# A change to a kernel

A Trainium2 kernel in raw Bass. Each change is traced through the code before it is run; then its result is given, and at the end why.

## The inputs

From the reference program:

~~~python
D_MODEL = 1024
BATCH = 1
SEQ = 512
DEPTH = 2
CHUNK = 64
Q_BLOCK = 128
N_MIXERS = 2
HEAD_DIM = 128
N_MEM = 256
MEM_HEADS = 4
MEM_WIDTH = MEM_HEADS * HEAD_DIM
MIX_WIDTH = 2 * D_MODEL
CONV_WIDTH = MIX_WIDTH - MEM_WIDTH
CONV_KERNEL = 31
ATT_HEADS = (MIX_WIDTH - MEM_WIDTH) // HEAD_DIM
ATT_WIDTH = ATT_HEADS * HEAD_DIM
IDX_HEADS = 8
IDX_DIM = 64
TOPK_MAX = 256
ALPHA = (2 * DEPTH) ** 0.25
BETA = (8 * DEPTH) ** -0.25
LN_EPS = 1e-5
NEG = -1e30
A_SIZES = (2 * CONV_WIDTH, MEM_WIDTH, MIX_WIDTH)
B_SIZES = (ATT_WIDTH, HEAD_DIM, HEAD_DIM, IDX_HEADS * IDX_DIM, IDX_DIM, IDX_HEADS, MEM_WIDTH, MIX_WIDTH)
A_IN = sum(A_SIZES)
B_IN = sum(B_SIZES)
DEPTH_2 = 1
GRID_W = 64
ATT_HEADS_2 = 8
ATT_KV_HEADS = 2
ATT_HEAD_DIM = 64
ATT_WIDTH_2 = ATT_HEADS_2 * ATT_HEAD_DIM
ATT_KV_WIDTH = ATT_KV_HEADS * ATT_HEAD_DIM
ROPE_THETA = 10000.0
HG_HEADS = 4
HG_DK = 128
HG_DV = 128
HG_WIDTH_K = HG_HEADS * HG_DK
HG_WIDTH_V = HG_HEADS * HG_DV
HG_CHUNK = 64
N_BRANCH = 2
def setup_inputs(seed=0):
    out = dict(first_inputs(seed))
    for name, value in second_inputs(seed + 1).items():
        if name != "x":
            out[name + "_2"] = value
    return out
def setup_inputs(seed=0):
    import zlib
    import numpy as np
    out = dict(_drawn_inputs(seed))
    spreads = {}
    factors = {'mem_ln_g': 8.0,
     'mem_ln_b': 6.698,
     'a_conv_b': 5.754,
     'a_ln_g': 3.393,
     'a_ln_b': 7.342,
     'b_w_mkv': 3.029,
     'b_post_b': 2.682,
     'norm_mix_2': 3.671,
     'q_norm_2': 8.0,
     'k_norm_2': 8.0,
     'hg_lb_raw_2': 6.561,
     'hg_out_norm_2': 16.009,
     'norm_ffn_2': 22.392,
     'norm_ple_2': 64.0}
    for name, (base, spread) in spreads.items():
        noise = np.random.default_rng([zlib.crc32(name.encode()), seed]).standard_normal(out[name].shape)
        drawn = base * np.exp(spread * noise) if base else spread * noise
        out[name] = __import__('jax').numpy.asarray(drawn.astype(out[name].dtype))
    for name, factor in factors.items():
        out[name] = (out[name] * factor).astype(out[name].dtype)
    return out
~~~

## The kernel

This version passes the check below. Parts that the changes do not touch are left out, as marked.

~~~python
from contextlib import ExitStack
import numpy as np
import concourse.bass as bass
from concourse import mybir
F32 = mybir.dt.float32
U32 = mybir.dt.uint32
U8 = mybir.dt.uint8
ALU = mybir.AluOpType
ACT = mybir.ActivationFunctionType
AX = mybir.AxisListType
ds = bass.ds
P = 128
T = 512
NB = T // P
D = 1024
KD = D // P
# ... lines 17 to 29 left out
NEG = -1e30
TAKEN = -3e38
HG_HEADS = 4
LEVELS = 7
ROPE_HEADS = 10
QKV = 768
PEER_HEADS = 8
PEER_K = 16
GATHERED = 2
UNITS = GATHERED * PEER_HEADS // 2
UNIT_ROWS = 2 * PEER_K
ROWS = GATHERED * PEER_HEADS * PEER_K
EARLY_ROWS = 48
EARLY_RING = 3
ROW_RING = 4
LAG = 8
HELD = 32
# ... lines 47 to 54 stand in the diff
SLOTS = {}
POS = {}
def _number(table, stages):
    at = 0
    for name, n in stages:
        table[name] = at
        at += n
    table["end"] = at
_number(SLOTS, [("u", 6), ("mkv_a", 2), ("qm_a", 1), ("gate_a", 4), ("mkv_bk", 1), ("out_a", 4), ("mkv_bv", 1),
                ("bfm", 4), ("bspec", 1), ("qm_b", 1), ("gate_b", 4), ("out_b", 4),
                ("aq", 1), ("akv", 1), ("hq", 1), ("hff", 1), ("hfb", 1), ("hg", 1), ("hi", 1),
                ("gate_c", 4), ("up", 2), ("wq", 6), ("ple", 2)])
_number(POS, [("u", 24), ("memT", 8), ("mkv_a", 6), ("qm_a", 4),
              ("mkv_bk", 4), ("out_a", 8), ("mkv_bv", 2), ("xT_a", 8),
              ("bfm", 16), ("bspec", 4), ("vT", 1), ("index", 24), ("qm_b", 4), ("gate_b", 4),
              ("out_b", 8), ("xT_c", 8),
              ("aq", 4), ("akv", 4), ("hq", 4), ("hff", 4), ("hfb", 4), ("hg", 4),
              ("qT", 4), ("kT", 2), ("gqa", 12), ("gate_c", 12),
              ("mT0", 2), ("mT1", 2), ("xT_f0", 2), ("xT_f1", 2), ("wq0a", 6), ("mT2", 2), ("wq1a", 6), ("mT3", 2),
              ("wq2a", 6), ("wq3a", 6), ("xT_f2", 2), ("xT_f3", 2), ("wq0b", 6), ("wq1b", 6), ("wq2b", 6), ("wq3b", 6)])
FM = {}
_number(FM, [("mem_g", 8), ("mem_b", 8), ("conv_b", 12), ("ln_g", 12), ("ln_b", 12),
             ("conv_w", CONV_T * TAPS), ("mix_g", 8), ("ple_g", 8), ("ffn_g", 8), ("lb0", 8), ("lb1", 8)])
CC = {}
_number(CC, [("ident", P), ("dist", 896), ("adm", P), ("slope", HEADS_B), ("cos", 128), ("sin", 128), ("iota", P), ("eps", 1)])
def quads_by(g):
    return max(0, min(64, (g - QUAD_FROM + 1) * 64 // (TILES - QUAD_FROM - 1)))
def quads_of(g):
    return range(quads_by(g - 1), quads_by(g)) if 0 <= g < TILES else range(0)
# ... lines 84 to 97 stand in the diff
    at = (r - EARLY_ROWS) % ROW_RING
    return EARLY_RING + at, (r - EARLY_ROWS) // ROW_RING + 1 + (EARLY_ROWS // EARLY_RING if at < EARLY_RING else 0)
def row_before(r):
    if r < EARLY_ROWS:
        return r - EARLY_RING if r >= EARLY_RING else None
    return r - ROW_RING if r >= EARLY_ROWS + ROW_RING else EARLY_ROWS - 1
def weighed_by(g):
    return 34 + 2 * g if g < 3 else rows_by(g - 3 if g < 60 else g) - LAG
def route_quota(g):
    first, second = min(1.0, (g + 1) / (PICKED_2 - 1)), max(0.0, min(1.0, (g + 1 - PICKED_2) / (PICKED_3 - PICKED_2 - 1)))
    return int(ROUTE_STEPS * (2 + 5 * first + 5 * second))
ROUTE_STEPS = 35
def routed_by_row(r):
    first, due = rows_by(TILES - 1), UNITS // 2 * UNIT_ROWS - 4
    steps = ROUTE_STEPS + 1
    return 12 * ROUTE_STEPS + 6 + (steps * (r - first + 1) // (due - first) if r < due
# ... lines 114 to 147 left out
def program(nc, x, xT, mem, wstream, fmvec, rows, norm_rows, consts, levels, subkeys, pT, proj, peer_u, peer_v,
            experts, out):
    with ExitStack() as ctx:
        def sb(name, shape, dt=F32):
            return ctx.enter_context(nc.sbuf_tensor(name, shape, dt))
        def sem(name):
            return ctx.enter_context(nc.semaphore(name))
        base = -(-nc.sbuf_base // 64) * 64
        sb("ARENA", [P, ARENA // 4 + 16])
        def at(name, shape, kib, dt=F32, more=0):
            return nc.alloc_sbuf_tensor_at(name, shape, dt, offset=base + 1024 * kib + more)
        X = at("X", [P, NB, D], 0)
        XT = at("XT", [P, KD, T], 16)
        W = at("W", [P, 2, 4096], 32)
        G = at("G", [P, 16 * T], 64)
        Y = at("Y", [P, 16 * T], 96)
        H = at("H", [P, 18 * T], 128)
        QC = at("QC", [P, 2, T], 164)
        PR = at("PR", [P, 2, T], 168)
        MK = at("MK", [P, 2, 2048], 172)
# ... lines 168 to 174 stand in the diff
        IT = at("IT", [P, 3, 2 * P], 160)
        ROW_U = ([at(f"EARLY_U{i}", [P, D], kib) for i, kib in enumerate((164, 168, 64))]
                 + [at(f"ROW_U{i}", [P, D], kib) for i, kib in enumerate((180, 184, 164, 168))])
        ROW_V = ([at(f"EARLY_V{i}", [P, D], kib) for i, kib in enumerate((68, 72, 76))]
                 + [at(f"ROW_V{i}", [P, D], kib) for i, kib in enumerate((188, 192, 172, 176))])
        XN = at("XN", [P, GATHERED, D], 196)
        HOT = at("HOT", [P, 1024], 204)
        CAND = at("CAND", [P, 512], 204)
        TOPV = at("TOPV", [P, 64], 208)
        TOPI = at("TOPI", [P, 64], 208, U32, 256)
        TOPF = at("TOPF", [P, 64], 208, F32, 512)
        BESTI = at("BESTI", [P, 32], 208, U32, 768)
        PARTI = at("PARTI", [P, 64], 208, U32, 896)
        PARTF = at("PARTF", [P, 64], 208, F32, 1152)
        UNIT_PK = at("UNIT_PK", [P, 64], 208, F32, 1408)
        UNIT_BG = at("UNIT_BG", [P, 32], 208, F32, 1664)
# ... lines 191 to 207 left out
        ps = [ctx.enter_context(nc.psum_tensor(f"ps{i}", [P, T], F32)) for i in range(8)]
        ident = C[:, 0:P]
        mem_tm = G[:, 0:2 * D]
        memT = H[:, 13 * T:13 * T + KD * N_MEM]
        RES = H[:, 0:NB * D]
# ... lines 213 to 275 left out
        UP_BANK, BUILD_BANK, IT_BANK = (ps[0], ps[1]), (ps[2], ps[3], ps[5]), ps[4]
# ... lines 277 to 312 left out
        bank_full = sem("bank_full")
# ... lines 314 to 378 left out
        hg_std = sem("hg_std")
        hg_normed = sem("hg_normed")
        hg_oT_full = sem("hg_oT_full")
        hg_y = sem("hg_y")
        gates_ready = sem("gates_ready")
        up_gated = sem("up_gated")
        tail_full = sem("tail_full")
        tail_free = sem("tail_free")
        loaded_out = [sem("loaded_out0"), sem("loaded_out1")]
        x_sum = sem("x_sum")
        f_root = sem("f_root")
        f_scale = sem("f_scale")
        h_ready = sem("h_ready")
        rows_gained = sem("rows_gained")
        sk_ready = sem("sk_ready")
        scores_out = sem("scores_out")
# ... lines 395 to 400 stand in the diff
        unit_gates = sem("unit_gates")
        u_loaded = [sem(f"u_loaded{k}") for k in range(ROW_RING)]
        v_loaded = [sem(f"v_loaded{k}") for k in range(ROW_RING)]
        u_loaded, v_loaded = u_loaded[0:EARLY_RING] + u_loaded, v_loaded[0:EARLY_RING] + v_loaded
        dots = sem("dots")
        acted = sem("acted")
        weights = sem("weights")
        v_added = sem("v_added")
        soft_in = sem("soft_in")
        soft_exp = sem("soft_exp")
        picked = sem("picked")
        it_full = sem("it_full")
        it_copied = sem("it_copied")
        quad_hot = sem("quad_hot")
        quad_scaled = sem("quad_scaled")
        built = sem("built")
# ... lines 417 to 441 left out
        class Chain:
            def __init__(self, eng, name, semaphore):
                self.eng, self.name, self.sem, self.n, self.off = eng, name, semaphore, 0, 0
            def count(self, ins):
                self.n += 1
                ins.then_inc(self.sem, 1)
                return self.n
            def after(self, n):
                if isinstance(self.off, int):
                    self.eng.wait_ge(self.sem, n)
                else:
                    hold(self.eng, self.name, self.sem, self.off + n)
            def link(self, ins):
                self.after(self.count(ins))
            def loop(self, times, per, body):
                base = self.n
                with self.eng.Fori(0, times) as i:
                    self.off = i * per
                    body(i)
# ... lines 461 to 466 stand in the diff
        def _(sp):
            for k in range(KD):
                sp.dma_start(XT[:, k, :], xT[k * P:(k + 1) * P, :]).then_inc(first_loaded[k], 16)
                sp.dma_start(W[:, 0, k * T:(k + 1) * T], wstream[0][:, k * T:(k + 1) * T]
                             ).then_inc(first_loaded[k] if k < KD - 1 else slot_loaded[0], 16)
            sp.dma_start(mem_tm.rearrange("p (b d) -> p b d", b=2),
                         mem.rearrange("(b p) d -> p b d", p=P)).then_inc(loaded_mem, 16)
            sp.dma_start(W[:, 1, :], wstream[1]).then_inc(slot_loaded[1], 16)
            sp.dma_start(V[:, :], fmvec).then_inc(loaded_const, 16)
            sp.dma_start(C[:, :], consts).then_inc(loaded_const, 16)
            sp.dma_start(HROWN[:, :], norm_rows[640:768].partition_broadcast(P)).then_inc(loaded_const, 16)
            sp.dma_start(X[:, :, :], x.rearrange("(b p) d -> p b d", p=P)).then_inc(loaded_x, 16)
            n = SLOTS["ple"]
            with sp.Fori(1, n // 2) as i:
                for s in range(2):
                    sp.wait_ge(slot_used, i * 2 + s - 1)
                    sp.dma_start(W[:, s, :], wstream[ds(i * 2 + s, 1)].rearrange("a p n -> (a p) n")
# ... lines 484 to 489 stand in the diff
            for m in range(2 * TILES):
                if m == 2:
                    sp.wait_ge(x_spilled, 16)
                if m >= STREAM_RING:
                    last = m - STREAM_RING
                    if last < TILES:
                        sp.wait_ge(a_full, last + 1)
                    else:
                        sp.wait_ge(v_used, last + 1 - TILES)
                sp.dma_start(STREAM[m % STREAM_RING][:, :], experts[m]).then_inc(streamed[m % STREAM_RING], 16)
            for i, b in enumerate(PLE_ORDER):
                for half in range(2):
                    cols = slice(half * T, (half + 1) * T)
                    sp.wait_ge(y_ready, 2 * i + half + 1)
                    sp.dma_start(out[0, b * P:(b + 1) * P, cols], xb(b)[:, cols]).then_inc(stored, 16)
            sp.wait_ge(stored, 16 * 2 * NB)
        @block.tensor
        def _(pe):
# ... lines 508 to 513 left out
            def project_fm(w, pos0, j, i_pos, rhs, tiles=4, between=None):
                w = w.rearrange("p (k n) -> p k n", k=KD)
                for m in range(tiles):
# ... lines 517 to 523 left out
                    mm.then_inc(bank_full, 1)
# ... lines 525 to 538 left out
            def mem_values(s, pos0):
                w = slot(s, 0).rearrange("p (k n) -> p k n", k=KD)
                for b in range(2):
# ... lines 542 to 546 left out
                    mm.then_inc(bank_full, 1)
                used()
            def transposes(pos, parts):
# ... lines 550 to 552 left out
                mm.then_inc(bank_full, 1)
# ... lines 554 to 570 left out
            def att_steps(stage, fill):
# ... lines 572 to 575 left out
                for t in range(len(tiles) + 4):
                    g = base + t
                    if t < len(tiles):
                        kind, h, b, n = tiles[t]
                        if t >= 2:
                            pe.wait_ge(at_exp if tiles[t - 2][0] == "mem" else at_max, g - 1)
                        q = yt(12 + h) if kind == "mem" else ht(h)
                        keys = kT[:, h * N_MEM:(h + 1) * N_MEM] if kind == "mem" else H[:, 12 * T:12 * T + n]
# ... lines 584 to 598 left out
                    if 0 <= t - 4 < len(tiles):
                        g = base + t - 4
                        kind, h, b, n = tiles[t - 4]
# ... lines 602 to 605 left out
                        for k in range(n // P):
                            v = vm[:, k * T + h * P:k * T + (h + 1) * P] if kind == "mem" else VT[:, k, :]
# ... lines 608 to 614 left out
            def out_projection(name):
                with pe.Fori(0, 2) as i:
                    for j in range(2):
                        w = slot(SLOTS[name], j, i).rearrange("p (k n) -> p k n", k=KD)
                        for b in range(NB):
# ... lines 620 to 627 left out
                            if j == 1:
                                mm.then_inc(bank_full, 1)
# ... lines 630 to 638 left out
            for k in range(KD):
# ... lines 640 to 642 left out
                for m in range(4):
                    mm = pe.matmul(ring(POS["u"] + m)[:, :], w[:, k, m * P:(m + 1) * P], XT[:, k, :],
                                   start=(k == 0), stop=(k == KD - 1))
                    if k == KD - 1:
                        mm.then_inc(bank_full, 1)
# ... lines 648 to 655 left out
            for k in range(KD):
                transposes(POS["memT"] + k, [mem_tm[:, b * D + k * P:b * D + (k + 1) * P] for b in range(2)])
# ... lines 658 to 711 left out
            for m in range(3):
# ... lines 713 to 716 left out
                mm.then_inc(bank_full, 1)
# ... lines 718 to 724 left out
            mm.then_inc(bank_full, 1)
# ... lines 726 to 729 left out
            for b in range(1, NB):
                for h in range(IDX_HEADS):
                    r = 64 * (h % 2)
                    bank(pos)
                    pe.matmul(ps[pos % 4][:, 0:(b + 1) * P],
                              H[r:r + 64, (14 + h // 2) * T + b * P:(14 + h // 2) * T + (b + 1) * P],
                              QC[r:r + 64, 1, 0:(b + 1) * P],
                              start=True, stop=True).then_inc(bank_full, 1)
# ... lines 738 to 748 left out
            def normed_transposes(name, src, ready, count):
                pe.wait_ge(ready, count)
                for k in range(KD):
                    transposes(POS[name] + k, [src[:, b * D + k * P:b * D + (k + 1) * P] for b in range(NB)])
            def stage_tm(name, i=None, slots=1, n=T):
                for j in range(slots):
                    w = slot(SLOTS[name], j, i).rearrange("p (k n) -> p k n", k=KD)
                    for b in range(NB):
# ... lines 757 to 761 left out
                        mm.then_inc(bank_full, 1)
# ... lines 763 to 778 left out
            def gqa_fill():
                for j in range(8):
# ... lines 781 to 784 left out
                    for k in range(KD):
                        mm = pe.matmul(ring(pos)[:, :], XT[:, k, b * P:(b + 1) * P], w[:, k, :],
                                       start=(k == 0), stop=(k == KD - 1))
                        if k == KD - 1:
                            mm.then_inc(bank_full, 1)
# ... lines 790 to 808 left out
            def gqa_outputs(half):
# ... lines 810 to 819 left out
                mm.then_inc(bank_full if half % 2 else gqa_half, 1)
# ... lines 821 to 841 left out
            def hgate_fill():
                for j in range(HGATES):
# ... lines 844 to 846 left out
                    for k in range(KD):
                        mm = pe.matmul(ring(pos)[:, :], XT[:, k, b * P:(b + 1) * P], w[:, k, :],
                                       start=(k == 0), stop=(k == KD - 1))
                        if k == KD - 1:
                            mm.then_inc(bank_full, 1)
# ... lines 852 to 943 left out
            def block_transposes(name, src, b):
                for half in range(2):
                    transposes(POS[f"{name}{b}"] + half,
                               [src[:, b * D + (4 * half + k) * P:b * D + (4 * half + k + 1) * P] for k in range(4)])
# ... lines 948 to 951 left out
            def xT_f(b):
                if b < GATHERED:
                    pe.wait_ge(rows_gained, b + 1)
                    block_transposes("xT_f", XN[:, :, :].rearrange("p b d -> p (b d)"), b)
# ... lines 956 to 958 left out
            def queries(name, q, blocks):
# ... lines 960 to 967 left out
                for n, b in enumerate(blocks):
# ... lines 969 to 973 left out
                    mm.then_inc(bank_full, 1)
# ... lines 975 to 1002 left out
            def tile_products(g):
                u = STREAM[g % STREAM_RING][:, :].rearrange("p (k e) -> p k e", k=KD)
                pe.wait_ge(streamed[g % STREAM_RING], 16 * (g // STREAM_RING + 1))
                if g >= 2:
                    pe.wait_ge(gelu_done, g - 1)
                for k in range(KD):
                    mm = pe.matmul(UP_BANK[g % 2][:, 0:256], u[:, k, :], XTD[:, k, :], start=(k == 0), stop=(k == KD - 1))
                mm.then_inc(a_full, 1)
            def picks_transposed(b):
                pe.wait_ge(picked, b - 1)
                if b == 3:
                    pe.wait_ge(it_copied, 1)
                for i, src in enumerate((PK[:, 0:P], PK[:, P:2 * P], BG[:, :])):
                    mm = pe.transpose(IT_BANK[:, i * P:(i + 1) * P], src, ident)
                mm.then_inc(it_full, 1)
            def build_quad(q):
                pe.wait_ge(quad_scaled, q + 1)
# ... lines 1020 to 1027 stand in the diff
                pe.wait_ge(streamed[m % STREAM_RING], 16 * (m // STREAM_RING + 1))
                for b in range(2):
                    for n in range(2):
                        mm = pe.matmul(acc(b, n)[:, :], GD[:, i * 256 + b * P:i * 256 + (b + 1) * P],
                                       STREAM[m % STREAM_RING][:, n * T:(n + 1) * T], start=(i == 0), stop=(i == TILES - 1),
                                       skip_group_check=True)
                        if i == TILES - 1:
                            mm.then_inc(acc_full, 1)
                if i < TILES - 1:
                    mm.then_inc(v_used, 1)
            def ple_transposes(i):
                b = PLE_ORDER[i]
                if i in (1, 3):
                    pe.wait_ge(y_ready, 2 if i == 1 else 4)
                for half in range(2):
                    pe.wait_ge(x_out[b], half + 1)
                    for k in range(4):
# ... lines 1045 to 1054 left out
                    mm = pe.matmul(ps[PLE_S[i][n]][:, :], PLE_X[i % 2][:, k * P:(k + 1) * P], w[:, k, :],
                                   start=(k == 0), stop=(k == KD - 1))
                mm.then_inc(ple_full, 1)
            def ple_proj(i):
                b = PLE_ORDER[i]
                w = PROJ.rearrange("p (k n) -> p k n", k=2)
                pe.wait_ge(loaded_proj, 32)
                if i == 3:
                    pe.wait_ge(ple_gate_ready, 6)
                for n in range(2):
                    for k in range(2):
                        mm = pe.matmul(ps[PLE_J[i][n]][:, :], PLE_P[:, k, b * P:(b + 1) * P], w[:, k, n * T:(n + 1) * T],
                                       start=(k == 0), stop=(k == 1))
                    mm.then_inc(ple_proj_full, 1)
            pe.wait_ge(tail_free, made)
            tile_products(0)
            for g in range(TILES):
                if g + 1 < TILES:
                    tile_products(g + 1)
                for b in (2, 3):
                    if g == (PICKED_2, PICKED_3)[b - 2] + TURNED:
                        picks_transposed(b)
                for q in quads_of(g):
                    build_quad(q)
            pe.wait_ge(quad_gated, 64)
            pe.wait_ge(tile_gated, sum(gated(g) > 0 for g in range(TILES)))
            pe.wait_ge(it_copied, 2)
            for i in range(TILES):
                tile_sums(i)
                if i == 96:
                    ple_transposes(0)
                if i in (102, 103):
                    ple_gates(0, i - 102)
                if i == 105:
                    ple_proj(0)
            ple_transposes(1)
            ple_transposes(2)
            for i in (1, 2):
                ple_gates(i, 0)
                ple_gates(i, 1)
# ... lines 1095 to 1100 left out
        def _(act):
# ... lines 1102 to 1104 left out
            def drain(pos, emit, i=None, per=0):
                if i is None:
                    act.wait_ge(bank_full, pos + 1)
                else:
                    hold(act, "act", bank_full, i * per + pos + 1)
                emit(ring(pos)).then_inc(bank_free, 1)
            def copy_to(dst, n=T):
                return lambda b: act.activation(dst, b[:, 0:n], ACT.Copy)
# ... lines 1113 to 1127 left out
            def att_steps(stage):
                tiles, base = (ATT_A, 0) if stage == "a" else (ATT_B, len(ATT_A))
                for t in range(len(tiles) + 5):
                    if t < len(tiles):
                        g = base + t
                        kind, h, b, n = tiles[t]
# ... lines 1134 to 1137 left out
                        act.activation(p, S_BANK[g % 2][:, 0:n] if kind == "mem" else p, ACT.Exp,
                                       bias=NM[:, g % 4:g % 4 + 1], scale=SCALE128 if kind == "mem" else 1.0,
                                       accum_out=SM[:, g % 4:g % 4 + 1]).then_inc(at_exp, 1)
                    if 0 <= t - 3 < len(tiles):
# ... lines 1142 to 1145 left out
                        act.activation(pT_copy(stage, g)[:, 0:n], pT_bank(g)[:, 0:n], ACT.Copy
# ... lines 1147 to 1150 left out
            def out_projection(name, n, roots=1):
                for half in range(2):
                    for b in range(NB):
                        drain(POS[name] + 4 * half + b, copy_to(RES[:, b * D + half * T:b * D + (half + 1) * T]))
# ... lines 1155 to 1167 left out
            with act.Fori(0, 3) as i:
                for j in range(4):
                    drain(POS["u"] + j, lambda b: act.activation(hrow(i * 4 + j, TAPS - 1, T), b[:, :], ACT.Copy),
# ... lines 1171 to 1185 left out
            def parts_copied(parts, n):
# ... lines 1187 to 1189 left out
                act.activation(MU[:, 1, :], parts[:, :], ACT.Copy).then_inc(ln_part_copied, 1)
                act.wait_ge(ln_full, n)
            parts_copied(MEAN_PARTS, 1)
            act.activation(MU[:, 0, :], MEAN_BANK[:, :], ACT.Copy, scale=1.0 / (32 * CONV_W)).then_inc(ln_copied, 1)
# ... lines 1194 to 1199 left out
            act.activation(MU[:, 1, :], VAR_BANK[:, :], ACT.Copy, scale=1.0 / (32 * CONV_W)).then_inc(ln_copied, 1)
# ... lines 1201 to 1214 left out
            with act.Fori(0, 2) as i:
                for j in range(8):
                    drain(POS["bfm"] + j, lambda b: act.activation(ht(i * 8 + j), b[:, :], ACT.Copy), i, 8)
            act.wait_ge(wi_part, 1)
            act.activation(WIT, WI_PARTS[:, :], ACT.Copy).then_inc(wi_copied, 1)
# ... lines 1220 to 1241 left out
            def scaled_transposes(name, g):
                for k in range(KD):
                    drain(POS[name] + k, lambda b: act.activation(XT[:, k, :], b[:, :], ACT.Copy, scale=fm(g, k))
                          if g else act.activation(XT[:, k, :], b[:, :], ACT.Copy))
# ... lines 1246 to 1275 left out
            def gqa_steps():
                n = len(PAIRS_C)
                for s in range(n + 3):
# ... lines 1279 to 1286 left out
                    if 1 <= s <= n:
# ... lines 1288 to 1290 left out
                        if half >= 3 and half % 2 == 1:
                            act.wait_ge(bank_full, gqa_pos(f"o{half // 2 - 1}") + 1)
                        for e in range(2):
                            g = GQA_BASE + 2 * (s - 1) + e
                            act.wait_ge(at_pT, g + 1)
                            act.activation(KEYS_FIRST[half % 2][:, e, :, b * P:(b + 1) * P],
                                           pT_bank(g).rearrange("p (k t) -> p k t", k=NB), ACT.Copy).then_inc(at_pTc, 1)
# ... lines 1298 to 1304 left out
            def head_outputs(i):
                hold(act, "act", hg_o_full, i + 1)
                act.activation(OH, HO_BANK[:, :], ACT.Copy)
# ... lines 1308 to 1316 left out
            def outputs_transposed(i):
                hold(act, "act", hg_oT_full, i + 1)
                act.activation(yt(i + 4), HO_BANK[:, :], ACT.Copy).then_inc(hg_y, 1)
            def direction(i, r, following, before=None):
# ... lines 1321 to 1348 left out
                act.activation(KDT, KV_BANK[:, :], ACT.Copy).then_inc(hg_kT_copied, 1)
# ... lines 1350 to 1373 left out
            def block_copies(name, b):
                for half in range(2):
                    drain(POS[f"{name}{b}"] + half, lambda bk: act.activation(
                        XT[:, 4 * half:4 * half + 4, b * P:(b + 1) * P],
                        bk[:, :].rearrange("p (k t) -> p k t", k=4), ACT.Copy))
            def row_roots(b):
                act.wait_ge(x_sum, 2 * b + 2)
                rows_b = XN[:, b, :] if b < GATHERED else RES[:, b * D:(b + 1) * D]
                ac.link(act.activation(rows_b, X[:, b, :], ACT.Square, accum_out=ST[:, 56 + b:57 + b]))
                act.activation(ST[:, 4 + b:5 + b], ST[:, 56 + b:57 + b], ACT.Sqrt, scale=1.0 / D, bias=EPS
                               ).then_inc(f_root, 1)
            def rows_scaled(b):
                act.wait_ge(f_scale, b + 1)
                rows_b = XN[:, b, :] if b < GATHERED else RES[:, b * D:(b + 1) * D]
                act.activation(rows_b, X[:, b, :], ACT.Copy, scale=ST[:, b:b + 1]).then_inc(h_ready, 1)
            def columns_gained(b):
                for half in range(2):
                    pos = POS[f"xT_f{b}"] + half
                    act.wait_ge(bank_full, pos + 1)
                    for k in range(4):
                        ins = act.activation(XTD[:, 4 * half + k, (b - 2) * P:(b - 1) * P], ring(pos)[:, k * P:(k + 1) * P],
                                             ACT.Copy, scale=fm("ffn_g", 4 * half + k))
                    ins.then_inc(bank_free, 1)
            def queries(name, q, blocks):
                c0, c1 = blocks[0] * P, (blocks[-1] + 1) * P
                for m in range(4):
                    drain(POS[name] + m, lambda bk: act.activation(QP[:, m, c0:c1], bk[:, 0:c1 - c0], ACT.Copy))
# ... lines 1401 to 1407 left out
            def row_weight(r):
# ... lines 1409 to 1414 left out
                act.activation(WEIGHT[:, at:at + 1], ACTED[:, at:at + 1], ACT.Copy, scale=GW[:, r:r + 1]
# ... lines 1416 to 1427 left out
            def picks_copied(b):
                act.wait_ge(it_full, b - 1)
                act.activation(IT[:, :, (b - 2) * P:(b - 1) * P], IT_BANK[:, 0:3 * P].rearrange("p (i t) -> p i t", i=3),
                               ACT.Copy).then_inc(it_copied, 1)
# ... lines 1432 to 1434 left out
                if g == 64:
                    act.wait_ge(unit_in, 4)
                    act.wait_ge(scores_out, 16)
                if g == 80:
                    act.wait_ge(soft_in, 1)
                if g == 88:
                    act.wait_ge(soft_in, 2)
                if g == 32:
                    act.wait_ge(v_added, EARLY_ROWS)
                if n > 0 and gated(g - 2) > 0:
                    act.wait_ge(tile_gated, sum(gated(a) > 0 for a in range(g - 1)))
                if n > 0:
                    ins = act.activation(WA[g % 2][:, 0:n], UP_BANK[g % 2][:, 0:n], ACT.Gelu_apprx_tanh)
                if n < 256:
                    ins = act.activation(GD[:, g * 256 + n:(g + 1) * 256], UP_BANK[g % 2][:, n:256], ACT.Gelu_apprx_tanh)
                ins.then_inc(gelu_done, 1)
# ... lines 1451 to 1457 stand in the diff
                act.wait_ge(built, q + 1)
                act.activation(DENSE[:, g + 1:TILES, 4 * q:4 * q + 4],
                               BUILD_BANK[q % 3][:, :].rearrange("p (t i) -> p i t", t=4)[:, g + 1:TILES, :], ACT.Copy
                               ).then_inc(gates_kept, 1)
            def ple_roots(i):
                b = PLE_ORDER[i]
                act.wait_ge(x_out[b], 2)
                if i >= 2:
                    act.wait_ge(y_ready, 2 * (i - 1))
                ac.link(act.activation(PLE_G[i % 2], xb(b), ACT.Square, accum_out=ST[:, 56 + b:57 + b]))
                act.activation(ST[:, 4 + b:5 + b], ST[:, 56 + b:57 + b], ACT.Sqrt, scale=1.0 / D, bias=EPS
                               ).then_inc(ple_root, 1)
            def ple_copies(i):
                act.wait_ge(ple_xT_full, 2 * i + 1)
                for m in range(4):
                    ins = act.activation(PLE_X[i % 2][:, m * P:(m + 1) * P], ps[PLE_T[i][0]][:, m * P:(m + 1) * P],
                                         ACT.Copy, scale=fm("ple_g", m))
# ... lines 1475 to 1496 left out
            rows_scaled(2)
            block_copies("mT", 3)
            row_weights(4)
            row_roots(3)
            queries("wq2a", 2, (0, 1))
            rows_scaled(3)
            row_weights(8)
            queries("wq3a", 3, (0, 1))
            row_weights(11)
            columns_gained(2)
            columns_gained(3)
            row_weights(14)
            for i, q in enumerate(DENSE_HEADS):
                queries(f"wq{i}b", q, (2, 3))
                row_weights(17 + 5 * i)
            for g in range(TILES):
                gelu(g)
                for b in (2, 3):
                    at_step = (PICKED_2, PICKED_3)[b - 2]
                    if g == at_step + SOFT_AFTER:
                        exponentials(b)
                    if g == at_step + TURNED_COPY:
                        picks_copied(b)
                ahead, behind = ones_ahead(g)
                for q in ahead:
                    scale_quad(q)
                row_weights(weighed_by(g))
                for q in quads_of(g):
                    keep_quad(q, g)
                for q in behind:
                    scale_quad(q)
# ... lines 1528 to 1533 stand in the diff
                    for n in range(2):
                        act.dma_start(PLE_W[n], wstream[SLOTS["ple"] + n]).then_inc(loaded_ple[n], 16)
                    act.dma_start(PROJ, proj).then_inc(loaded_proj, 16)
                    act.dma_start(PLE_P, pT.rearrange("(k p) t -> p k t", p=P)).then_inc(loaded_proj, 16)
                    act.dma_start(XB, x_kept).then_inc(x_back, 16)
                if r == rows_by(TILES - 1) + 87:
                    ple_copies(0)
                    ple_roots(0)
                if r == rows_by(TILES - 1) + 93:
                    ple_sigmoid(0)
                if r == ROWS - 16:
                    ple_copies(1)
                    ple_copies(2)
                if r == ROWS - 14:
                    ple_roots(1)
                    ple_roots(2)
# ... lines 1550 to 1557 left out
        def _(pool):
# ... lines 1559 to 1589 left out
            def gather_u(r):
# ... lines 1591 to 1595 left out
                if r == EARLY_ROWS:
                    pool.wait_ge(bank_full, POS["wq3b"] + 6)
# ... lines 1598 to 1613 left out
        def _(dve):
# ... lines 1615 to 1641 left out
            row_norm(lambda k: mem_tm[:, k * D:(k + 1) * D], 2, lambda k: mem_tm[:, k * D:(k + 1) * D],
# ... lines 1643 to 1677 left out
            def att_steps(stage):
                tiles, base = (ATT_A, 0) if stage == "a" else (ATT_B, len(ATT_A))
                def bias_of(t):
                    kind, h, b, n = tiles[t]
# ... lines 1682 to 1687 left out
                for t in range(len(tiles) + 6):
                    if t < len(tiles):
                        g = base + t
                        kind, h, b, n = tiles[t]
                        mx, nm = MX[:, g % 4:g % 4 + 1], NM[:, g % 4:g % 4 + 1]
                        sc = S_BANK[g % 2]
                        if kind == "dsa":
# ... lines 1695 to 1698 left out
                        if kind == "dsa":
# ... lines 1700 to 1704 left out
                        dve.tensor_scalar(nm, mx, -1.0 if kind == "dsa" else -SCALE128, None, ALU.mult
# ... lines 1706 to 1751 left out
            def layer_end(name, n, rows_at, rest=None):
                def residual(half, b):
                    cols = slice(half * T, (half + 1) * T)
                    dve.wait_ge(bank_free, POS[name] + 4 * half + b + 1 + 4)
                    ch.link(dve.scalar_tensor_tensor(X[:, b, cols], X[:, b, cols], ALPHA,
                                                     RES[:, b * D + half * T:b * D + (half + 1) * T],
# ... lines 1758 to 1808 left out
            def rms_sum(b, col):
                ch.link(dve.tensor_tensor_reduce(out=RES[:, b * D:(b + 1) * D], in0=X[:, b, :], in1=X[:, b, :],
                                                 scale=1.0, scalar=0.0, op0=ALU.mult, op1=ALU.add,
                                                 accum_out=ST[:, col + b:col + b + 1]))
            def rms_block(b, n):
                rms_sum(b, 56)
                dve.tensor_scalar(ST[:, 4 + b:5 + b], ST[:, 56 + b:57 + b], 1.0 / D, RMS_EPS, ALU.mult, ALU.add
# ... lines 1816 to 1818 left out
                return dve.tensor_scalar(RES[:, b * D:(b + 1) * D], X[:, b, :], ST[:, b:b + 1], None, ALU.mult)
# ... lines 1820 to 1894 left out
            dve.wait_ge(bank_full, gqa_pos("o3") + 1)
# ... lines 1896 to 2002 left out
            def branch(b, j):
                dve.wait_ge(gates_ready, b + 1)
                for n in range(2):
                    g = G[:, b * 2048 + j * D + n * T:b * 2048 + j * D + (n + 1) * T]
                    m = tm(MKF, 0, D, b, n * T, T)
# ... lines 2008 to 2026 left out
            def gained_rows(b):
                dve.wait_ge(h_ready, b + 1)
                dve.wait_ge(loaded_rows, 32 * 2 + 16)
                dve.tensor_tensor(XN[:, b, :], XN[:, b, :], ROWF, ALU.mult).then_inc(rows_gained, 1)
# ... lines 2031 to 2133 left out
            powers_b = EXB[:, :].rearrange("p (h k) -> p h k", h=PEER_HEADS)
            def soft_start(b):
                dve.tensor_tensor(powers_b, best_b, best_b[:, :, 0:1].broadcast_to(heads), ALU.subtract).then_inc(soft_in, 1)
            def soft_end(b):
                dve.wait_ge(soft_exp, b - 1)
                ch.link(dve.tensor_reduce(SMX[:, :], powers_b, AX.X, ALU.add))
                ch.link(dve.reciprocal(SMX[:, :], SMX[:, :]))
                dve.tensor_tensor(best_b, powers_b, SMX[:, :].rearrange("p (h o) -> p h o", o=1).broadcast_to(heads), ALU.mult
                                  ).then_inc(picked, 1)
            route_steps, drawn = routes(), 0
            def draw_to(n):
                nonlocal drawn
                while drawn < n and next(route_steps, None) is None:
                    drawn += 1
            def row_dot(r):
                at, uses = row_place(r)
# ... lines 2150 to 2155 stand in the diff
            def row_add(r):
                at, uses = row_place(r)
                b = r // P
                dve.wait_ge(v_loaded[at], 16 * uses)
                dve.wait_ge(weights, r + 1)
                if r > 0:
                    dve.wait_ge(v_added, r)
                dve.scalar_tensor_tensor(X[:, b, :], ROW_V[at][:, :], WEIGHT[:, r % HELD:r % HELD + 1], X[:, b, :],
                                         ALU.mult, ALU.add).then_inc(v_added, 1)
                if r % P == P - 1:
                    dve.wait_ge(v_added, r + 1)
                    dve.sem_inc(x_out[b], 2)
            softened, done_rows = 1, 0
            def rows_to(end):
                nonlocal softened, done_rows
                while done_rows < end:
# ... lines 2172 to 2182 left out
                draw_to(drawn + 1)
            residual_sum(2)
            unit_softmax(0)
            rows_to(1)
            row_factor(2)
            rows_to(4)
            draw_to(ROUTE_STEPS + 13)
            rows_to(6)
            draw_to(ROUTE_STEPS + 23)
            rows_to(8)
            residual_sum(3)
            rows_to(9)
            row_factor(3)
            for r in range(10, rows_by(-1) + 1):
                draw_to(min(ROUTE_STEPS + 23 + 2 * (r - 9), 2 * ROUTE_STEPS + 2))
                rows_to(r)
# ... lines 2199 to 2208 stand in the diff
            def quad_gates(q, g):
                dve.wait_ge(gates_kept, q + 1)
                view = DENSE[:, 0:g + 1, 4 * q:4 * q + 4]
                dve.tensor_tensor(view, view, BUILD_BANK[q % 3][:, :].rearrange("p (t i) -> p i t", t=4)[:, 0:g + 1, :],
                                  ALU.mult).then_inc(quad_gated, 1)
            def tile_gates(g):
                n = gated(g)
                dve.wait_ge(gelu_done, g + 1)
                dve.tensor_tensor(GD[:, g * 256:g * 256 + n], GD[:, g * 256:g * 256 + n], WA[g % 2][:, 0:n], ALU.mult
                                  ).then_inc(tile_gated, 1)
            def add_sums(b):
                dve.wait_ge(x_back, 16)
                for n in range(2):
                    cols = slice(n * T, (n + 1) * T)
                    dve.wait_ge(acc_full, 2 * (b - 2) + n + 1)
                    dve.tensor_tensor(xb(b)[:, cols], xb(b)[:, cols], acc(b, n)[:, :], ALU.add).then_inc(x_out[b], 1)
# ... lines 2225 to 2231 left out
                b = PLE_ORDER[i]
                dve.wait_ge(ple_root, i + 1)
                dve.reciprocal(ST[:, b:b + 1], ST[:, 4 + b:5 + b]).then_inc(ple_scale_ready, 1)
            def ple_out(i):
                b = PLE_ORDER[i]
                for n in range(2):
                    cols = slice(n * T, (n + 1) * T)
                    gate = PLE_G[i % 2][:, n * T:(n + 1) * T]
                    dve.wait_ge(ple_gate_ready, 2 * i + n + 1)
                    dve.wait_ge(ple_proj_full, 2 * i + n + 1)
                    ch.link(dve.tensor_tensor(gate, gate, ps[PLE_J[i][n]][:, :], ALU.mult))
                    dve.tensor_tensor(xb(b)[:, cols], xb(b)[:, cols], gate, ALU.add).then_inc(y_ready, 1)
            for g in range(TILES):
                draw_to(route_quota(g))
                for b in (2, 3):
                    at_step = (PICKED_2, PICKED_3)[b - 2]
                    if g == at_step - 1:
                        while blocks_routed < b:
                            draw_to(drawn + 1)
                    if g == at_step + SOFT_END:
                        soft_end(b)
                ahead, behind = ones_ahead(g)
                for q in ahead:
                    quad_ones(q)
                if gated(g) > 0:
                    tile_gates(g)
                rows_to(rows_by(g))
                for q in quads_of(g):
                    quad_gates(q, g)
                for q in behind:
                    quad_ones(q)
            for r in range(rows_by(TILES - 1), ROWS):
                at_row = r - rows_by(TILES - 1)
                draw_to(routed_by_row(r))
                if at_row == 87:
                    ple_scale(0)
                if at_row == 89:
                    ple_factor(0)
                if at_row == 97:
# ... lines 2271 to 2313 left out
def out_slots(w):
    return [w[k:k + D, n:n + T].reshape(KD, P, T).transpose(1, 0, 2).reshape(P, -1)
            for n in range(0, w.shape[1], T) for k in range(0, w.shape[0], D)]
def lay_out(i):
# ... lines 2318 to 2324 left out
    spec = np.concatenate([bw[:, 2048:2304], bw[:, 2304:2368], bw[:, 2304:2368], bw[:, 2368:2376],
                           np.zeros((D, 120), bw.dtype)], 1)
# ... lines 2327 to 2329 left out
    akv = np.concatenate([cw[:, 512:768], np.zeros((D, 256), cw.dtype)], 1)
    rest = slots_of(cw[:, 768:])
    w += slots_of(cw[:, 0:512]) + slots_of(akv) + rest[0:3] + [rest[4], rest[3]] + rest[5:]
    w += [i[n][0].reshape(4, P, D).transpose(1, 0, 2).reshape(P, -1) for n in ("w_up_att_2", "w_up_hg_2")]
    wq = slots_of(i["peer_wq_2"][0])
    w += wq + wq[0:2]
    proj = i["ple_proj_2"][0].reshape(2, P, D).transpose(1, 0, 2).reshape(P, -1)
# ... lines 2337 to 2345 left out
    experts = np.concatenate([i["peer_u_2"][0].reshape(TILES, P, KD, P).transpose(0, 3, 2, 1).reshape(TILES, P, D),
                              i["peer_v_2"][0].reshape(TILES, P, D)])
# ... lines 2348 to 2351 left out
OUT_SHAPE = (1, T, D)
def kernel(**inputs):
# ... lines 2354 to 2357 left out
    args = {k: nc.dram_tensor(k, v.shape, mybir.dt.from_np(v.dtype), kind="ExternalInput").ap()
            for k, v in arrays.items()}
    args["out"] = nc.dram_tensor("out", OUT_SHAPE, F32, kind="ExternalOutput").ap()
    program(nc, **args)
    return run(nc, [arrays], core_ids=[0]).results[0]["out"]
~~~

## The check

Each version is built for the chip and then run in the instruction-level simulator with its race detector on. The run must end, and the outputs must be finite and agree with the reference within bounds. A version can fail by a data race, a semaphore race, a deadlock, NaN or inf, wrong values, a read of memory that it has not written, or a refusal by the build. The simulator fills memory that was never written with NaN and refuses most reads of bytes that still belong to an earlier tile.

## Change 1, to the kernel above

~~~diff
--- before.py
+++ after.py
@@ -47,8 +47,9 @@
 TILES = 128
 STREAM_RING = 3
 PICKED_2, PICKED_3 = 40, 74
-SOFT_AFTER, SOFT_END, TURNED, TURNED_COPY = 5, 6, 8, 9
+SOFT_AFTER, SOFT_END, TURNED, TURNED_COPY = 8, 3, 11, 12
 QUAD_FROM = 82
+ONE_RING = 3
 DENSE_HEADS = (2, 3, 0, 1)
 ARENA = 215360
 SCALE128 = float(128 ** -0.5)
@@ -84,14 +85,14 @@
 def gated(g):
     return 4 * quads_by(g - 1)
 def ones_ahead(g):
-    free = quads_by(g - 1) + 2
+    free = quads_by(g - 1) + ONE_RING
     return [q for q in quads_of(g + 1) if q < free], [q for q in quads_of(g + 1) if q >= free]
 def rows_by(g):
     if g < 0:
         return 46
     if g <= QUAD_FROM:
-        return 46 + (g + 1) * 3 // 5
-    return rows_by(QUAD_FROM) + (g - QUAD_FROM) // 2
+        return 46 + (g + 1) // 2
+    return rows_by(QUAD_FROM) + (g - QUAD_FROM) * 2 // 3
 def row_place(r):
     if r < EARLY_ROWS:
         return r % EARLY_RING, r // EARLY_RING + 1
@@ -168,7 +169,7 @@
         SIG = at("SIG", [P, 4, T], 188)
         HROWN = at("HROWN", [P, P], 204)
         STREAM = [at(f"STREAM{i}", [P, D], kib) for i, kib in enumerate((24, 28, 8))]
-        ONE = [at("ONE0", [P, 2, 4, P], 12), at("ONE1", [P, 2, 4, P], 204)]
+        ONE = [at("ONE0", [P, 2, 4, P], 12), at("ONE1", [P, 2, 4, P], 204), at("ONE2", [P, 2, 4, P], 200)]
         XTD = at("XTD", [P, KD, 2 * P], 16)
         KEPT = at("KEPT", [P, 2048], 16)
         GD = at("GD", [P, 256 * P], 32)
@@ -395,6 +396,8 @@
         scores_back = sem("scores_back")
         x_spilled = sem("x_spilled")
         x_back = sem("x_back")
+        xn_stored = sem("xn_stored")
+        xn_back = sem("xn_back")
         unit_in = sem("unit_in")
         unit_exp = sem("unit_exp")
         unit_picked = sem("unit_picked")
@@ -461,6 +464,7 @@
                     assert self.n - base == per, (self.n - base, per)
                 self.n, self.off = base + times * per, 0
         scores_kept = nc.dram_tensor("scores_kept", [P, 2048], F32, kind="Internal").ap()
+        xn_kept = nc.dram_tensor("xn_kept", [P, D], F32, kind="Internal").ap()
         x_kept = nc.dram_tensor("x_kept", [P, 2, D], F32, kind="Internal").ap()
         block = ctx.enter_context(nc.Block())
         @block.sync
@@ -484,6 +488,9 @@
                                  ).then_inc(slot_loaded[s], 16)
             sp.wait_ge(sk_ready, 4)
             sp.dma_start(scores_kept, SCORES[1]).then_inc(scores_out, 16)
+            sp.wait_ge(rows_gained, 2)
+            sp.wait_ge(bank_full, POS["xT_f1"] + 2)
+            sp.dma_start(xn_kept, XN[:, 1, :]).then_inc(xn_stored, 16)
             sp.wait_ge(h_ready, 4)
             sp.dma_start(x_kept, X[:, 2:4, :]).then_inc(x_spilled, 16)
             sp.wait_ge(bank_full, POS["xT_f2"] + 2)
@@ -1020,8 +1027,8 @@
                 if q >= 3:
                     pe.wait_ge(quad_gated, q - 2)
                 for i in range(4):
-                    mm = pe.matmul(BUILD_BANK[q % 3][:, i * P:(i + 1) * P], ONE[q % 2][:, 1, i, :],
-                                   ONE[q % 2][:, 0, i, :], start=True, stop=True)
+                    mm = pe.matmul(BUILD_BANK[q % 3][:, i * P:(i + 1) * P], ONE[q % ONE_RING][:, 1, i, :],
+                                   ONE[q % ONE_RING][:, 0, i, :], start=True, stop=True)
                 mm.then_inc(built, 1)
             def tile_sums(i):
                 m = TILES + i
@@ -1451,7 +1458,7 @@
             def scale_quad(q):
                 act.wait_ge(quad_hot, q + 1)
                 for i in range(4):
-                    ins = act.activation(ONE[q % 2][:, 1, i, :], ONE[q % 2][:, 1, i, :], ACT.Copy,
+                    ins = act.activation(ONE[q % ONE_RING][:, 1, i, :], ONE[q % ONE_RING][:, 1, i, :], ACT.Copy,
                                          scale=IT[:, 2, 4 * q + i:4 * q + i + 1])
                 ins.then_inc(quad_scaled, 1)
             def keep_quad(q, g):
@@ -1528,6 +1535,8 @@
             for r in range(rows_by(TILES - 1) - LAG, ROWS):
                 if r == rows_by(TILES - 1):
                     act.wait_ge(a_full, TILES)
+                    act.wait_ge(built, 64)
+                    act.dma_start(XN[:, 1, :], xn_kept).then_inc(xn_back, 16)
                     act.dma_start(KEPT[:, :], scores_kept).then_inc(scores_back, 16)
                 if r == rows_by(TILES - 1) + 64:
                     act.wait_ge(v_used, 68)
@@ -2150,6 +2159,8 @@
                 dve.wait_ge(u_loaded[at], 16 * uses)
                 if r >= HELD:
                     dve.wait_ge(weights, r - HELD + 1)
+                if r == P:
+                    dve.wait_ge(xn_back, 16)
                 dve.tensor_tensor_reduce(out=ROW_U[at][:, :], in0=ROW_U[at][:, :], in1=XN[:, r // P, :], scale=1.0,
                                          scalar=0.0, op0=ALU.mult, op1=ALU.add,
                                          accum_out=DOT[:, r % HELD:r % HELD + 1]).then_inc(dots, 1)
@@ -2199,10 +2210,12 @@
             def quad_ones(q):
                 if q % 32 == 0:
                     dve.wait_ge(it_copied, q // 32 + 1)
-                if q >= 2:
-                    dve.wait_ge(built, q - 1)
+                if q >= ONE_RING:
+                    dve.wait_ge(built, q - ONE_RING + 1)
+                if q == ONE_RING - 1:
+                    dve.wait_ge(xn_stored, 16)
                 wide = [P, 2, 4, P]
-                dve.tensor_tensor(ONE[q % 2][:, :, :, :],
+                dve.tensor_tensor(ONE[q % ONE_RING][:, :, :, :],
                                   IOTA.rearrange("p (a t i) -> p a t i", a=1, t=1).broadcast_to(wide),
                                   IT[:, 0:2, 4 * q:4 * q + 4].rearrange("p a (t i) -> p a t i", i=1).broadcast_to(wide),
                                   ALU.is_equal).then_inc(quad_hot, 1)
~~~

### Trace

1. The diff, hunk by hunk.
- Constants: SOFT_AFTER 5→8, SOFT_END 6→3, TURNED 8→11, TURNED_COPY 9→12, new ONE_RING = 3.
- `ones_ahead` uses ONE_RING. `rows_by` slopes become 1/2 up to QUAD_FROM and 2/3 after.
- ONE2 is added at KiB 200.
- Semaphores xn_stored and xn_back, and DRAM tensor xn_kept.
- SP stores XN[:, 1, :]. PE and ACT index ONE by `q % ONE_RING`.
- ACT reloads XN[:, 1, :] at row rows_by(127), after `built` 64.
- DVE waits xn_back at r == 128. `quad_ones` waits `built, q - 2` from q = 3, and xn_stored at q = 2.

2. Space and shape. XN is [P, 2, 1024] F32 at 196, so 8192 bytes covering 196 to 204, and XN[:, 1, :] is 200 to 204. ONE2 is 2·4·128·4 = 4096 bytes, exactly that half. XN[:, 0, :] is untouched. The arena does not grow. xn_kept is [P, D], which matches both DMA sides.

3. Is XN[:, 1, :] finished before the store and before ONE2 overwrites it? SP waits `rows_gained, 2` (the DVE gain of block 1) and `bank_full, POS["xT_f1"] + 2` (both PE transposes of it). DVE waits `xn_stored, 16` before quad 2. A full 16 is what the Trainium skill (DMA: Bandwidth & Descriptors) requires for landed data, and the source has then been read. The SP wait sits before `h_ready, 4`, and xT_f1 precedes wq0a and everything later in POS, so SP does not wait for its own later work. Ordered.

4. Reload. ACT waits `built, 64`, so PE has read every ONE2 use. xn_kept's store is ordered through xn_stored, DVE quad 2, quad_hot and ACT. New rows_by(82) = 46 + 41 = 87 and rows_by(127) = 87 + 90//3 = 117. Dots on block 1 start at r = 128, after 117, and carry `dve.wait_ge(xn_back, 16)`. Dots below 128 read XN[:, 0, :]. No stale read there.

5. Ring of three. q = 3 waits built 1 (quad 0), q = 4 waits built 2, q = 63 waits built 61 (quad 60). Each is the last user of that slot. In `ones_ahead`, q < quads_by(g-1) + 3 means quad q-3 belongs to step g-1 or earlier, so the wait points backwards. In the behind list, q-3 is at most quads_by(g+1) - 4, and a step adds at most 2 quads, so it lies within step g or earlier. The BUILD_BANK ring was already 3 and is unchanged.

6. Row pace. ACT from g = 3 on and before g = 60 weighs rows_by(g-3) - 8. At g = 31 that is 46 + 14 - 8 = 52, which covers the 48 that `v_added, EARLY_ROWS` at g = 32 needs. The exact lag of row_add in `rows_to` is left out, so that part stays open.

7. The softmax handshake. Its two ends moved in opposite directions. ACT runs `exponentials(b)` at at_step + 8, and DVE runs `soft_end(b)` at at_step + 3, beginning with `dve.wait_ge(soft_exp, b - 1)`. DVE at step at_step + 3 therefore cannot go on until ACT reaches step at_step + 8. Does ACT need anything from later DVE steps on the way?

8. Block 2: DVE stops at step 43, having done rows_by(42) = 67 rows. ACT must pass steps up to 47 and then gelu(48). Its largest weight request is weighed_by(47) = rows_by(44) - 8 = 46 + 22 - 8 = 60, below 67. gelu(48) needs tile 48, which PE issues in its step 47. PE's `picks_transposed(2)` comes at 51. quads_of is empty and gated is 0 here. ACT reaches 48, runs the exponentials, and DVE goes on. No hang for block 2.

9. Block 3: DVE stops at step 77 on `soft_exp` 2, with rows_by(76) = 84 rows done. ACT must reach g = 74 + 8 = 82. Row weights: weighed_by(81) = rows_by(81) - 8 = 87 - 8 = 79, satisfied by 84. gelu(80) needs soft_in 1, which block 2 gave. gelu(81) and earlier have their PE tiles: PE has no picks transposition until 74 + 11 = 85 and no quad before 82.

10. The quad work at ACT step 81 remains. quads_by(81) = 0·64//45 = 0 and quads_by(82) = 1·64//45 = 1, so quads_of(82) = {0}. `ones_ahead(81)` gives free = 0 + 3 and ahead = [0]. ACT at g = 81 therefore calls `scale_quad(0)`, which begins `act.wait_ge(quad_hot, q + 1)`, that is quad_hot ≥ 1. The only printed increment of quad_hot is in DVE's `quad_ones`, and `quad_ones(0)` is issued in DVE step 81 from the same ahead list. DVE is still at step 77.

11. The cycle: DVE step 77 `soft_end(3)` waits for soft_exp 2. That comes from ACT step 82 `exponentials(3)`. ACT step 81 waits for quad_hot 1. That comes from DVE step 81, behind step 77 in DVE's own program. The Trainium skill (PSUM page) states that the ScalarE and VectorE queues are strict FIFO, so neither stream can step past its wait.

12. Could soft_exp reach 2 earlier? The body of `exponentials` is left out. `soft_end(2)` waits for 1 and `soft_end(3)` for 2, which fits one increment per block. The printed ACT loop calls it only at 48 and 82. With the old constants ACT ran it at 79 and DVE waited at 80, both before step 81, so this cycle did not exist.

13. The other users of the moved constants are consistent: picks transposed at 51 and 85, copied at 52 and 86. Quad 32 first appears around g = 105, so its `it_copied` 2 would be in time. These do not break the cycle.

14. Weighing. The XN spill, the reload and the three-slot ring close on their waits. The ACT–DVE cycle at steps 81 and 77 follows from fixed program order and does not depend on timing. Forecast: the run stops with DVE waiting on soft_exp and ACT waiting on quad_hot, and PE and the rest queue behind them.

Verdict before the run: it deadlocks (chance of passing: 4 in 100).

### Result

The version deadlocked.

~~~text
DeadlockException: Deadlock detected!
simulate(): machine quiescent with 36 timeline(s) still parked — deadlock:
  core 0 I-12030: parked on SemWait { wait: SyncWait { sync_type: semaphore, id: 217, ant_name: Some("dots"), wait_mode: sem_ge_imm, wait_value: Some(85), wait_reg: None }, receive_overhead_ns: 8 }
  core 0 I-18539: parked on SemWait { wait: SyncWait { sync_type: semaphore, id: 222, ant_name: Some("soft_exp"), wait_mode: sem_ge_imm, wait_value: Some(2), wait_reg: None }, receive_overhead_ns: 7 }
  core 0 I-331: parked on SemWait { wait: SyncWait { sync_type: semaphore, id: 235, ant_name: Some("a_full"), wait_mode: sem_ge_imm, wait_value: Some(85), wait_reg: None }, receive_overhead_ns: 0 }
  core 0 I-5606: parked on SemWait { wait: SyncWait { sync_type: semaphore, id: 227, ant_name: Some("quad_scaled"), wait_mode: sem_ge_imm, wait_value: Some(1), wait_reg: None }, receive_overhead_ns: 29 }
[cut]
~~~

## Trying a fix

Step 11 found it: `soft_exp` 2 is DVE parked at step 77, and `quad_scaled` 1 is PE behind ACT's unprinted `quad_hot` wait in the cut part. The constants line did it; the exponentials must precede ACT step 81, and `soft_end` must follow them.

~~~diff
--- before.py
+++ after.py
@@ -48,5 +48,5 @@
 STREAM_RING = 3
 PICKED_2, PICKED_3 = 40, 74
-SOFT_AFTER, SOFT_END, TURNED, TURNED_COPY = 8, 3, 11, 12
+SOFT_AFTER, SOFT_END, TURNED, TURNED_COPY = 5, 6, 11, 12
 QUAD_FROM = 82
 ONE_RING = 3
~~~

ACT now runs the exponentials at steps 45 and 79, and DVE takes them at 46 and 80, both before `quad_ones(0)` and `scale_quad(0)` at 81. The later transpositions at 51 and 85 only gain room. The spill, the ring of three and the new row pace stay. Their stretch after step 81 has not yet run, so a fault hidden there is the remaining risk; the counts traced for it close, so a pass is likely. Chance of passing: 86 in 100.

The patched version passed the check.

The run confirms the cure: with 5 and 6 the exponentials and `soft_end(3)` stand at steps 79 and 80, ahead of quad 0 (not run on a chip). It gives up the change's 8 and 3, also for block 2. The first "must" in the cause is too strong: by the printed order, `SOFT_AFTER` 8 with `SOFT_END` 9 also breaks the cycle, since DVE then issues `quad_ones(0)` at 81 before waiting at 83; no run tested that. The second is too strong if it speaks of step numbers: in the failing run block 2 got through with its exponentials at step 48 and `soft_end(2)` at 43. The later transpositions do not only gain room: the copies at 52 and 86 come three steps later than before the change, nearer to quads 0 and 32, whose `quad_ones` stand at steps 81 and 104.

## Why change 1 failed

The deciding rule is in the code: each engine meets its waits in written order, and the strict FIFO queues that the Trainium skill's PSUM page gives ScalarE and VectorE agree with it. Before the change, offsets 5 and 6 put both ends of the block 3 handshake ahead of the first quad's. A chip would hang as well (not run), since no timing breaks the cycle.

The trace in hindsight. The forecast was right, and by the real cause. Steps 7 and 9 to 11 decided it, step 10 above all, and they hold. Step 12 rested partly on the left-out body of `exponentials`; the parked wait for `soft_exp` 2 settles that no earlier increment supplies it. Step 6 left the lag of `row_add` in `rows_to` open; the failing run got past that point, to DVE step 77, and the patched version ran to the end. The spill, the reload, the ring of three, the row pace and the picks at 51 and 85 remain in the patched version.

To carry over. When a change moves either end of a semaphore handshake between two engines' loops, list every wait the signalling engine meets before its signal, separately for each block, and check that none needs, directly or through another engine, an increment the waiting engine issues only after its own wait.
